# A change to a kernel

A Trainium2 kernel in Tile. Each change is traced through the code before it is run; then its result is given, and at the end why.

## The inputs

From the reference program:

~~~python
D_MODEL = 1024
BATCH = 1
SEQ = 256
DEPTH = 2
F32 = jnp.float32
CTX_LEN = 256
GRID_W = 64
HEAD_DIM = 64
GROUP_WIDTH = D_MODEL // 4
BLOCK = 128
NORM_EPS = 1e-6
ROPE_BASE = 10000.0
SWA_HEADS = GROUP_WIDTH // HEAD_DIM
SWA_KV_HEADS = SWA_HEADS // 2
WINDOW = 128
RET_HEADS = GROUP_WIDTH // HEAD_DIM
RET_CHUNK = 128
DIFF_HEADS = GROUP_WIDTH // HEAD_DIM
DIFF_DIM = HEAD_DIM // 2
LRU_WIDTH = GROUP_WIDTH
LRU_BLOCKS = 4
LRU_BLOCK = LRU_WIDTH // LRU_BLOCKS
CONV_WIDTH = 4
LRU_C = 8.0
D_FF = 2816
N_EXPERTS = 8
TOP_K = 2
D_FF_EXPERT = 3584
PROJ_WIDTHS = (
    SWA_HEADS * HEAD_DIM, SWA_KV_HEADS * HEAD_DIM, SWA_KV_HEADS * HEAD_DIM,
    RET_HEADS * HEAD_DIM, RET_HEADS * HEAD_DIM, RET_HEADS * HEAD_DIM, RET_HEADS * HEAD_DIM,
    DIFF_HEADS * 2 * DIFF_DIM, DIFF_HEADS * 2 * DIFF_DIM, DIFF_HEADS * HEAD_DIM,
    LRU_WIDTH, LRU_WIDTH)
D_IN = sum(PROJ_WIDTHS)
kernel_name = 'hybrid_parallel_heads_dit_block'
~~~

The reference program's inputs, by name, type and shape:

~~~text
x: float32 [1, 256, 1024]
c: float32 [1, 1024]
ctx: float32 [1, 256, 1024]
c_ctx: float32 [1024]
w_ada: float32 [2, 1024, 6144]
b_ada: float32 [2, 6144]
g_norm1: float32 [2, 1024]
g_norm2: float32 [2, 1024]
w_in: float32 [2, 1024, 2816]
w_out: float32 [2, 1024, 1024]
attn_sink: float32 [2, 4]
ret_decay_logit: float32 [2, 2, 4]
ret_gn: float32 [2, 256]
diff_lambda: float32 [2, 4, 32]
diff_gn: float32 [2, 256]
conv_w: float32 [2, 4, 256]
conv_b: float32 [2, 256]
lru_wa: float32 [2, 2, 4, 64, 64]
lru_ba: float32 [2, 2, 256]
lru_wx: float32 [2, 2, 4, 64, 64]
lru_bx: float32 [2, 2, 256]
lru_lambda: float32 [2, 2, 256]
ffn_w1: float32 [1, 1024, 2816]
ffn_w3: float32 [1, 1024, 2816]
ffn_w2: float32 [1, 2816, 1024]
moe_router: float32 [1, 1024, 8]
moe_w1: float32 [1, 8, 1024, 3584]
moe_w3: float32 [1, 8, 1024, 3584]
moe_w2: float32 [1, 8, 3584, 1024]
final_norm: float32 [1024]
~~~

## The kernel

This version passes the check below. Parts that the changes do not touch are left out, as marked.

~~~python
import math
from contextlib import ExitStack, nullcontext
import numpy as np
import concourse.bass as bass
import concourse.tile as tile
from concourse import mybir
F32 = mybir.dt.float32
F32R = mybir.dt.float32r
I32 = mybir.dt.int32
U32 = mybir.dt.uint32
AF = mybir.ActivationFunctionType
ALU = mybir.AluOpType
AX = mybir.AxisListType
PSUM = bass.MemoryType.PSUM
P = 128
D = 1024
KT = D // P
NL = 256
NT = 512
HD = 64
WINDOW = 128
EPS = 1e-6
FF = 2816
NF = FF // P
HF = NF // 2
NE = 8
# ... lines 27 to 35 stand in the diff
NEG = -1e30
GELU_C = math.sqrt(2.0 / math.pi)
_LC = {}
_off = 0
for _l in range(2):
    for _n, _w in (("b_ada", 48), ("g1", 8), ("g2", 8), ("retgn", 2), ("diffgn", 2), ("convw", 8),
                   ("convb", 2), ("ba", 4), ("bx", 4), ("lam", 4), ("sink", 4), ("dec", 8), ("dl", 128)):
        _LC[_l, _n] = (_off, _w)
        _off += _w
for _n, _w in (("final", 8), ("c", 16), ("eps", 1)):
    _LC[0, _n] = (_off, _w)
    _off += _w
NCST = _off
_TA = {n: i * P for i, n in enumerate(("ident", "ones", "half", "r64", "r32"))}
# ... lines 50 to 56 stand in the diff
class Net:
    def __init__(self, ctx, tc, I, out):
        self.ctx, self.tc, self.nc, self.I, self.out = ctx, tc, tc.nc, I, out
        nc = self.nc
        self.uid = 0
        self.const = ctx.enter_context(tc.tile_pool(name="const", bufs=1))
        self.cst = self.const.tile([P, NCST], F32, name="cst")
        self.tab = self.const.tile([P, NTA], F32, name="tab")
        self.X = self.const.tile([P, KT, NT], F32, name="X")
        self.mod = [self.const.tile([P, 48, 2], F32, name=f"mod{l}") for l in range(2)]
        self.amp = [[self.const.tile([P, KT, 2], F32, name=f"amp{l}{i}") for i in range(2)] for l in range(2)]
        self.sc = self.const.tile([P, KT, 32], F32, name="sc")
        nc.sync.dma_start(self.cst, I["cst"])
        nc.sync.dma_start(self.tab, I["tab"])
        for h in range(2):
            nc.sync.dma_start(self.X[:, 4 * h:4 * h + 4], I["xT"][:, 4 * h:4 * h + 4])
        self.nr = [0, 0]
# ... lines 74 to 80 stand in the diff
    def nm(self, s):
        self.uid += 1
        return f"{s}_{self.uid}"
    def c(self, name, l=0, i=None, n=1):
        o, w = _LC[l, name]
        return self.cst[:, o:o + w] if i is None else self.cst[:, o + i:o + i + n]
    def t(self, name, n=P):
        if name in _TR:
            return self.tabr[:, _TR[name]:_TR[name] + n]
        return self.tab[:, _TA[name]:_TA[name] + n]
    def stile(self, tag, dt, base, i):
        n = self.nr[i]
        self.nr[i] += 1
        more = self.extra[1 + i] if self.extra else 0
        own = n % (base + more) >= base
        pool, bufs, t = (self.extra[0], more, tag + "x") if own else (self.stream, base, tag)
        return pool, dict(tag=t, bufs=bufs)
    def dq(self):
        self.ndq += 1
        return self.nc.scalar if self.ndq <= 8 and self.ndq % 2 else self.nc.sync
    def raw(self, src, n=2048):
        pool, kw = self.stile("raw", F32, 3, 0)
        t = pool.tile([P, 2048], F32, name=self.nm("raw"), **kw)
        self.dq().dma_start(t[:, :n], src)
        return t
    def wtile(self, name):
        pool, kw = self.stile("w", F32R, 3, 1)
        return pool.tile([P, 2048], F32R, name=self.nm(name), **kw)
    def split(self, t, n=2048, step=1024):
        if self.wide:
            hi, lo = self.wtile("whi"), self.wtile("wlo")
# ... lines 112 to 121 stand in the diff
            m = min(step, n - c)
            w = self.wtile("w")
            hi, lo = w[:, :1024], w[:, 1024:]
            self.nc.scalar.activation(hi[:, :m], t[:, c:c + m], AF.Copy)
            self.nc.vector.tensor_sub(lo[:, :m], t[:, c:c + m], hi[:, :m].bitcast(F32))
            out.append((hi, lo))
        return out
    def weights(self, src, n=2048, step=1024):
        return self.split(self.raw(src, n), n, step)
    def to_parts(self, hi, lo, src):
        self.nc.scalar.activation(hi, src, AF.Copy)
        return self.nc.vector.tensor_sub(lo, src, hi.bitcast(F32))
    def mm3(self, out, lhi, llo, rhi, rlo, first, last):
        mm = self.nc.tensor.matmul
        mm(out, llo, rhi, start=first, stop=False)
# ... lines 137 to 148 left out
    def ada(self, l, g, scratch):
        nc = self.nc
        st = {}
        def step(k):
            if k == 0:
                st["ps"] = self.ps.tile([P, 512], F32, tag="ada", name=self.nm("ada"), bufs=1)
            w = self.raw(self.I["ada"][l, g, k])
# ... lines 156 to 176 left out
    def ada_first(self, b, scratch):
        nc = self.nc
        ps = self.ps.tile([P, 512], F32, tag="ada", name=self.nm("ada"), bufs=1)
        for h in range(2):
            w = self.raw(self.I["ada0"][b, h])
# ... lines 182 to 190 left out
        nc.vector.reduce_sum(r, pt.rearrange("p (c j r) -> p c r j", j=4, r=32)[:, :, 0:2], AX.X)
# ... lines 192 to 198 left out
    def tick(self, n=1):
        for _ in range(n):
            if self.bg:
                self.bg.pop(0)()
    def mcol(self, l, i, k, s):
        return self.mod[l][:, i * 8 + k, s:s + 1]
    def squares(self, k, n, pool):
        nc = self.nc
        sq = pool("nsq" if k else "nacc")
        nc.scalar.activation(sq[:, :n], self.X[:, k, :n], AF.Square)
# ... lines 209 to 236 left out
    def modulate(self, l, i, n, hhi, hlo, r, k, tmp):
        nc = self.nc
        y = tmp()
        for s in range(n // NL):
            c = slice(s * NL, (s + 1) * NL)
            a, b = self.amp[l][i][:, k, s:s + 1], self.mcol(l, 3 * i, k, s)
            nc.vector.scalar_tensor_tensor(y[:, c], self.X[:, k, c], a, r[:, c], ALU.mult, ALU.mult)
            nc.scalar.activation(hhi[:, k, c], y[:, c], AF.Identity, bias=b)
            nc.vector.scalar_tensor_tensor(hlo[:, k, c], y[:, c], b, hhi[:, k, c].bitcast(F32), ALU.add, ALU.subtract)
    def mixers(self, l, r=None):
        nc, tc, I = self.nc, self.tc, self.I
        full = l == 0
        nq = NT if full else NL
        with ExitStack() as cx:
            mp = cx.enter_context(tc.tile_pool(name=f"mix{l}", bufs=1))
# ... lines 252 to 256 left out
            mk = {"o": lambda: mp.tile([P, KT, NT], F32, tag="o", name=self.nm("o")),
                  "V": lambda: mp.tile([P, 4, 640], F32, tag="V", name=self.nm("V"))}
            mk["o"]()
            mk["V"]()
            self.T("first", "qk")
            steps = [self.vproj(l, ch, hhi, hlo) for ch in range(2)]
            if not full:
                next(steps[0])
# ... lines 265 to 274 left out
            for b in range(4):
                if l == 0 and b < 3:
                    self.ada_first(b + 1, self.T)
                if b == 0 and full:
                    next(steps[0])
                for k in (2 * b, 2 * b + 1):
                    self.modulate(l, 0, NT, hhi, hlo, r, k, lambda: self.T("y", "qk"))
                if b == 3:
                    if not full:
                        self.tick()
                    o, V = mk["o"](), mk["V"]()
                    steps[0].send(V)
                else:
                    next(steps[0])
            nc.scalar.activation(bd[:, 0, :1], hlo[:, KT - 1, :1].bitcast(F32), AF.Copy)
            nc.scalar.activation(self.tm[:, :1], hlo[:, KT - 1, :1].bitcast(F32), AF.Copy)
            nc.sync.dma_start(bd, I["lrubd"][l])
            nc.sync.dma_start(self.tm, I["tabm"])
            for _ in range(4):
                next(steps[1])
            steps[1].send(V)
            cols = self.small(l)
            def proj(w, i, n):
                hi, lo = w[i]
                ps = self.ps.tile([P, 512], F32, tag="mm", name=self.nm("pp"))
                for k in range(KT):
                    s = slice(k * P, (k + 1) * P)
                    self.mm3(ps[:, :n], hi[:, s], lo[:, s], hhi[:, k, :n], hlo[:, k, :n], k == 0, k == KT - 1)
                return ps
            def pair(j, n):
                w = self.weights(I["win"][l, j])
                self.tick(TICKS[l][0][j])
                return [proj(w, i, n) for i in range(2)]
            lx = [self.lru_in(l, j, ps) for j, ps in enumerate(pair(0, NT))]
# ... lines 309 to 319 left out
            w = self.weights(I["wink"][l], 1024)
# ... lines 321 to 325 left out
            for k in range(KT):
                self.to_parts(ohi[:, k, :nq], olo[:, k, :nq], o[:, k, :nq])
            for j in range(4):
                w = self.weights(I["wout"][l, j])
                for i in range(2):
                    m = 2 * j + i
                    hi, lo = w[i]
                    ps = self.ps.tile([P, 512], F32, tag="mm", name=self.nm("po"))
                    for k in range(KT):
                        s = slice(k * P, (k + 1) * P)
                        self.mm3(ps[:, :nq], hi[:, s], lo[:, s], ohi[:, k, :nq], olo[:, k, :nq], k == 0, k == KT - 1)
# ... lines 337 to 342 left out
    def vproj(self, l, ch, hhi, hlo):
# ... lines 344 to 346 left out
        for k0 in range(0, KT, 2):
            if k0 % 4 == 0:
                w = self.weights(self.I["winv"][l, ch, k0 // 4], 1280, 640)
            V = yield
            hi, lo = w[k0 // 2 % 2]
            for tt in range(4):
                ts = slice(tt * P, (tt + 1) * P)
                for k in (k0, k0 + 1):
                    ws = slice((k - k0) * 320, (k - k0 + 1) * 320)
                    mm(pv[tt][:, :320], hhi[:, k, ts], lo[:, ws], start=k == 0, stop=False)
                    mm(pv[tt][:, :320], hhi[:, k, ts], hi[:, ws], start=False, stop=False)
                    mm(pv[tt][:, :320], hlo[:, k, ts], hi[:, ws], start=False, stop=k == KT - 1)
# ... lines 359 to 361 left out
    def residual(self, l, i, m, ps, n):
        for s in range(n // NL):
            sl = slice(s * NL, (s + 1) * NL)
            self.nc.vector.scalar_tensor_tensor(self.X[:, m, sl], ps[:, sl], self.mcol(l, i, m, s),
                                                self.X[:, m, sl], ALU.mult, ALU.add)
    SLOTS = dict(qk=10, a=8, p=5, pt=3, n=3, hn=2)
# ... lines 368 to 389 left out
    def small(self, l):
# ... lines 391 to 411 left out
        nc.vector.reduce_sum(lam[:, 0:2], dl2, AX.X)
# ... lines 413 to 523 left out
    def transpose_p(self, ps, nk):
        nc = self.nc
        out = []
        for i0 in range(0, nk, 2):
            pt = self.ps.tile([P, 512], F32, tag="tp", name=self.nm("ptp"))
            for hd, p in enumerate(ps):
# ... lines 530 to 536 left out
    def blocks(self, full):
        return [(0, 0, 4), (P, 0, 4)] + ([(2 * P, NL, 2), (3 * P, NL, 2)] if full else [])
    def pv(self, po, q0, k0, nk, pts, V, vcols):
        for i in range(nk):
            for hd, vcol in enumerate(vcols):
# ... lines 542 to 544 left out
    def diff(self, l, q, k, V, cols, o, full):
        nc = self.nc
        n = NT if full else NL
        for j in range(2):
            po = self.ps.tile([P, 512], F32, tag="acc", name=self.nm("do"), bufs=1)
            for q0, k0, nk in self.blocks(full):
                w = nk * P
                pw = []
                for h in (2 * j, 2 * j + 1):
                    pm = []
                    mx = self.S("mx", 8, 6)
                    for m in range(2):
# ... lines 557 to 560 left out
                        nc.vector.reduce_max(mx[:, m:m + 1], ps[:, :w], AX.X, negate=True)
# ... lines 562 to 578 left out
    def swa(self, l, q, k, V, cols, o, full):
# ... lines 580 to 582 left out
        for j in range(2):
            po = self.ps.tile([P, 512], F32, tag="acc", name=self.nm("ao"), bufs=1)
            r = j * HD
            for bi, (q0, k0, nk) in enumerate(self.blocks(full)):
                w = nk * P
                pw = []
                for h in (2 * j, 2 * j + 1):
# ... lines 590 to 597 left out
                    nc.vector.reduce_max(mx[:, 0:1], ps[:, :w], AX.X)
# ... lines 599 to 609 left out
    def retention(self, l, q, k, g, V, cols, o, full):
# ... lines 611 to 613 left out
        for i in range(3):
            t = self.T("dist")[:, :384]
            nc.sync.dma_start(t, self.I["dist"][:, i])
            dist.append(t)
        for j in range(2):
            po = self.ps.tile([P, 512], F32, tag="acc", name=self.nm("ro"), bufs=1)
            for h in (2 * j, 2 * j + 1):
# ... lines 621 to 623 left out
                for qs, keys in [(0, ((0, 0), (1, 0), (2, 1), (3, 1)))] + ([(NL, ((2, 0), (3, 0)))] if full else []):
                    for i, (kt, tb) in enumerate(keys):
# ... lines 626 to 641 left out
    def ffn(self, l):
        nc, I = self.nc, self.I
        with self.tc.tile_pool(name="ffn", bufs=1) as fp:
            hhi = self.hp.tile([P, KT, NT], F32R, tag="hhi", name="fhhi")
            hlo = self.hp.tile([P, KT, NT], F32R, tag="hlo", name="fhlo")
            self.extra = (fp, 2, 2)
# ... lines 648 to 655 left out
            for hf in range(2):
# ... lines 657 to 659 left out
                while f < HF:
                    nf = 2 if f == 0 else 1
                    w = [self.weights(I["ffn13"][hf * HF + f + i]) for i in range(nf)]
                    pss = [[self.ps.tile([P, 512], F32, tag=t, name=self.nm("pf")) for t in ("mm", "sc")] for _ in range(nf)]
# ... lines 664 to 666 left out
                    for i, q, k in todo:
                        hi, lo = w[i][q]
                        s = slice(k * P, (k + 1) * P)
                        self.mm3(pss[i][q], hi[:, s], lo[:, s], hhi[:, k, :], hlo[:, k, :], k == 0, k == KT - 1)
                    for i in range(nf):
# ... lines 672 to 674 left out
                        self.to_parts(uhi[:, f + i, :], ulo[:, f + i, :], u)
                    f += nf
                    self.tick()
                for m in range(KT):
                    w = self.weights(I["ffn2"][hf, m], HF * P)
                    ps = self.ps.tile([P, 512], F32, tag=("mm", "sc")[m % 2], name=self.nm("pf2"))
                    for f in range(HF):
                        hi, lo = w[f // 8]
                        s = slice(f % 8 * P, (f % 8 + 1) * P)
                        self.mm3(ps, hi[:, s], lo[:, s], uhi[:, f, :], ulo[:, f, :], f == 0, f == HF - 1)
# ... lines 685 to 689 left out
    def route_start(self, l):
        nc, rp = self.nc, self.rp
        st = self.rt = {}
        mk = st["mk"] = lambda name, shape, dt=F32: rp.tile(shape, dt, name=name)
        st["tab"] = mk("tabs", [P, NTS])
        st["rw"] = mk("rw", [P, KT, NE])
        nc.sync.dma_start(st["tab"], self.I["tabs"])
        nc.sync.dma_start(st["rw"], self.I["router"])
        bias = mk("rbias", [P, NE])
        def step(half):
# ... lines 700 to 706 left out
            for tt in range(2):
                nc.scalar.activation(self.X[:, 4 * half:4 * half + 4, NL + tt * P:NL + (tt + 1) * P],
                                     pt.rearrange("p (k c) -> p k c", k=4), AF.Copy)
            pb = self.ps.tile([P, 512], F32, tag="ada", name=self.nm("shr"), bufs=1)
            for i in range(4):
                nc.tensor.matmul(pb[:, :NE], sh[:, i * P:(i + 1) * P], st["rw"][:, 4 * half + i], start=i == 0, stop=i == 3)
            if half == 0:
                nc.vector.tensor_copy(bias, pb[:, :NE])
            else:
                nc.vector.tensor_add(bias, bias, pb[:, :NE])
        st["bias"] = bias
        return [lambda: step(0), lambda: step(1)]
    def route_step(self, l, m):
        nc, st = self.nc, self.rt
        x = self.X[:, m, :NL]
        if m == 0:
            st["lg"] = [self.ps.tile([P, 512], F32, tag="tp", name=self.nm("lgt")) for _ in range(2)]
# ... lines 724 to 734 left out
        for tt in range(2):
            zz = z[:, tt * P:(tt + 1) * P]
            nc.tensor.matmul(st["lg"][tt][:, :NE], zz, st["rw"][:, m], start=m == 0, stop=m == KT - 1)
            nc.tensor.transpose(st["zt"][2 * tt + m // 4][:, m % 4 * P:(m % 4 + 1) * P], zz, self.t("ident"))
    def route(self, l):
        nc, st = self.nc, self.rt
        mk = st["mk"]
        tab = st["tab"]
        upper, io8 = tab[:, :P], tab[:, P:P + 8]
# ... lines 744 to 746 left out
        rs = st["rs"] = mk("rrs", [P, 2])
        nc.scalar.activation(rs, ps[:, :2], AF.Sqrt, bias=self.c("eps"), scale=1.0 / D)
        nc.vector.reciprocal(rs, rs)
        M = mk("M", [P, 2, NE])
        gate = mk("gate", [P, 2, NE])
        T2 = range(2)
        lg, mx, fx, w, oh = ([mk(f"{n}{tt}", sh) for tt in T2] for n, sh in (
            ("lgt", [P, NE]), ("mx", [P, 8]), ("fx", [P, 8]), ("w", [P, 4]), ("oh", [P, 2, NE])))
        ix = [mk(f"ix{tt}", [P, 8], U32) for tt in T2]
        for tt in T2:
            nc.vector.scalar_tensor_tensor(lg[tt], st["lg"][tt][:, :NE], rs[:, tt:tt + 1], st["bias"], ALU.mult, ALU.add)
# ... lines 758 to 760 left out
            nc.vector.tensor_scalar(oh[tt][:, 1], io8, fx[tt][:, 1:2], None, ALU.is_equal)
            nc.vector.scalar_tensor_tensor(M[:, tt], io8, fx[tt][:, 0:1], oh[tt][:, 1], ALU.is_equal, ALU.add)
# ... lines 763 to 766 left out
        pm = mk("pm", [P, 2, NE])
        nc.vector.tensor_scalar(pm, M, -4096.0, 4096.0, ALU.mult, ALU.add)
        self.rows(0, M[:, :, 0])
        nc.vector.tensor_add(pm, pm, ps[:, 0:16].rearrange("p (t e) -> p t e", t=2))
        nc.vector.tensor_add(pm[:, 1], pm[:, 1], ps[:, 16:24])
        tot = mk("tot", [P, 2, NE])
        nc.vector.tensor_copy(tot.rearrange("p t e -> p (t e)"), ps[:, 16:32])
        st["top"], st["fx"] = (mx, oh, w), fx
        st["lists"] = tot, pm, gate
        self.spos, self.sgate = ([[v[:, tt, 0:1]] for tt in T2] for v in (pm, gate))
    def rows(self, half, after):
        nc, st = self.nc, self.rt
        late = st["mk"](f"late{half}", [P, 2])
        nc.vector.scalar_tensor_tensor(late, after, 0.0, st["rs"], ALU.mult, ALU.add)
        for tt in range(2):
            xs = self.X[:, 4 * half:4 * half + 4, NL + tt * P:NL + (tt + 1) * P]
            zt = st["zt"][2 * tt + half].rearrange("p (k c) -> p k c", k=4)
            ins = nc.vector.scalar_tensor_tensor(xs, zt, late[:, tt:tt + 1], xs, ALU.mult, ALU.add)
        return ins
    def gates(self):
        nc, st = self.nc, self.rt
        T2 = range(2)
        mx, oh, w = st["top"]
        gate = st["lists"][2]
        for tt in T2:
            nc.vector.tensor_sub(w[tt][:, 0:1], mx[tt][:, 1:2], mx[tt][:, 0:1])
            nc.scalar.activation(w[tt][:, 1:2], w[tt][:, 0:1], AF.Exp)
            nc.vector.tensor_scalar(w[tt][:, 2:3], w[tt][:, 1:2], 1.0, None, ALU.add)
            nc.vector.reciprocal(w[tt][:, 2:3], w[tt][:, 2:3])
            nc.vector.tensor_mul(w[tt][:, 3:4], w[tt][:, 1:2], w[tt][:, 2:3])
            nc.vector.tensor_scalar(oh[tt][:, 0], st["tab"][:, P:P + 8], st["fx"][tt][:, 0:1], w[tt][:, 2:3],
                                    ALU.is_equal, ALU.mult)
            nc.vector.scalar_tensor_tensor(gate[:, tt], oh[tt][:, 1], w[tt][:, 3:4], oh[tt][:, 0], ALU.mult, ALU.add)
# ... lines 800 to 806 stand in the diff
        ln = mk("len", [P, NE])
        nc.vector.tensor_add(ln, tot[:, 0], tot[:, 1])
        nc.vector.tensor_add(key, key, ln)
        kf = key.unsqueeze(1).to_broadcast([P, NE, NE])
        ke = key.unsqueeze(2).to_broadcast([P, NE, NE])
        nc.vector.tensor_tensor(cmp, kf, ke, ALU.is_gt)
        nc.vector.reduce_sum(rank, cmp, AX.X)
        perm = mk("perm", [P, NE, NE])
        nc.vector.tensor_tensor(perm, rank.unsqueeze(1).to_broadcast([P, NE, NE]),
                                io8.unsqueeze(2).to_broadcast([P, NE, NE]), ALU.is_equal)
        def by_slot(name, v):
            tmp = mk(name + "_t", [P, NE, NE])
            nc.vector.tensor_mul(tmp, perm, v.unsqueeze(1).to_broadcast([P, NE, NE]))
            r = mk(name, [P, NE])
            nc.vector.reduce_sum(r, tmp, AX.X)
# ... lines 822 to 833 stand in the diff
                r = by_slot(f"{n}{tt}", v[:, tt])
                at[tt] += [r[:, q:q + 1] for q in range(1, NE)]
    def places(self, s, base, width):
        nc, mo = self.nc, self.mo
        G = mo.tile([P, 2, P], F32, tag="G", name=self.nm("G"), bufs=2)
        sp = mo.tile([P, 4], F32, tag="spb" if s == 1 else "sp", name=self.nm("spb"),
                     bufs=2 if s == 1 else 3)
        for tt in range(2):
            at = self.spos[tt][s]
            if base:
                nc.vector.tensor_scalar(sp[:, tt:tt + 1], at, float(-base), None, ALU.add)
# ... lines 845 to 854 stand in the diff
        else:
            xs = [mo.tile([P, KT, P], F32R, tag=f"x{i}{big}{width if big else ''}", name=self.nm("xg"),
# ... lines 857 to 863 stand in the diff
                for tt in range(2):
                    nc.tensor.matmul(px[:, k * width:(k + 1) * width], self.X[:, kk, NL + tt * P:NL + (tt + 1) * P],
                                     G[:, tt, :width], start=tt == 0, stop=tt == 1)
            v = px.rearrange("p (k c) -> p k c", k=nk)
            sl = slice(part * nk, (part + 1) * nk)
# ... lines 869 to 882 stand in the diff
        for tt in range(2):
            nc.tensor.matmul(pt[:, NL:NL + 1], G[:, tt], self.sgate[tt][s], start=tt == 0, stop=tt == 1)
        self.acopy(GT, pt[:, :NL])
        nc.vector.tensor_copy(sp[:, 2:3], pt[:, NL:NL + 1])
        return xs, GT, sp[:, 2:3]
    def combine(self, l, n, y, GT, gc, last=False):
        nc, mo = self.nc, self.mo
        yh = mo.tile([P, 512], F32R, tag="yh", name=self.nm("yh"), bufs=2)
        yl = mo.tile([P, 512], F32R, tag="yl", name=self.nm("yl"), bufs=2)
        nc.scalar.activation(yh, y, AF.Copy, scale=gc)
        nc.vector.scalar_tensor_tensor(yl, y, gc, yh.bitcast(F32), ALU.mult, ALU.subtract)
        for m2 in range(2):
            pool, tag = (self.hpp, "h") if last else (self.aux, "x")
# ... lines 896 to 903 left out
    def combine_pair(self, l, y, GT, gc, last=False):
        nc, mo = self.nc, self.mo
        yh = mo.tile([P, 512], F32R, tag="yh", name=self.nm("yh"), bufs=2)
        yl = mo.tile([P, 512], F32R, tag="yl", name=self.nm("yl"), bufs=2)
        nc.scalar.activation(yh, y, AF.Copy, scale=gc)
        nc.vector.scalar_tensor_tensor(yl, y, gc, yh.bitcast(F32), ALU.mult, ALU.subtract)
        for n in range(2):
            r = slice(n * 64, (n + 1) * 64)
            for m2 in range(2):
                pool, tag = (self.hpp, "h") if last else (self.aux, "x")
                pc = pool.tile([P, 512], F32, tag=tag, name=self.nm("pc"))
                for i in range(2):
                    ms = slice((2 * m2 + i) * P, (2 * m2 + i + 1) * P)
                    o = pc[:, i * NL:(i + 1) * NL]
                    nc.tensor.matmul(o, yl[r, ms], GT[r], start=True, stop=False)
# ... lines 919 to 927 stand in the diff
                   start=kh + kk == 0, stop=kh == 1 and kk == 3)
    def hidden_pair(self, a):
        nc, mo = self.nc, self.mo
        pt = self.hpp.tile([P, 512], F32, tag="h", name=self.nm("ht"))
        for i in range(4):
            nc.tensor.transpose(pt[:, i * P:(i + 1) * P], a[:, i * P:(i + 1) * P], self.t("ident"))
        v = pt.rearrange("p (f w c) -> p f w c", f=4, w=2)
        h = mo.tile([P, 4, 64], F32, tag="hn", name=self.nm("hn"), bufs=2)
        nc.scalar.activation(h, v[:, :, 0], AF.Silu)
        nc.vector.tensor_mul(h, h, v[:, :, 1])
# ... lines 938 to 944 stand in the diff
                   start=j == 0 and f == 0, stop=j == NCH - 1 and f == 3)
    def up(self, expert, j, wi, kh, blocks, pss):
# ... lines 947 to 953 stand in the diff
            for x, i, kk in todo:
                mm(ps, xs[x][:, 4 * kh + kk], ws[kk // 2][i][:, kk % 2 * 512:(kk % 2 + 1) * 512],
                   start=kh == 0 and (x, i, kk) == todo[0], stop=kh == 1 and (x, i, kk) == todo[-1])
    def hidden(self, acts):
        nc, mo = self.nc, self.mo
        parts = []
        for a in acts:
            pt = self.hpp.tile([P, 512], F32, tag="h", name=self.nm("ht"))
            hh = mo.tile([P, 4, P], F32R, tag="hh", name=self.nm("hh"), bufs=2)
            if len(a) == 1:
                for i in range(4):
                    nc.tensor.transpose(pt[:, i * P:(i + 1) * P], a[0][:, i * P:(i + 1) * P], self.t("ident"))
                hl = mo.tile([P, 4, P], F32R, tag="hl", name=self.nm("hl"), bufs=2)
                self.to_parts(hh, hl, pt.rearrange("p (f c) -> p f c", f=4))
                parts.append((hh, hl))
            else:
# ... lines 970 to 973 left out
                m = mo.tile([P, 256], F32, tag="nm", name=self.nm("nm"), bufs=1)
                nc.scalar.activation(m, pt[:, :256], AF.Silu)
                nc.vector.tensor_mul(m, m, pt[:, 256:])
                self.to_parts(hh[:, :, :64], hh[:, :, 64:], m.rearrange("p (f c) -> p f c", f=4))
                parts.append((hh,))
# ... lines 979 to 985 stand in the diff
            todo.sort(key=lambda t: (t[2], t[0], -t[1]))
            for x, i, f in todo:
                mm(yn, hs[x][:, f], ws[f // 2][i][:, f % 2 * 512:(f % 2 + 1) * 512],
# ... lines 989 to 1004 stand in the diff
            return s, j, self.hidden_pair(acts) if paired(caps[s]) else self.hidden(acts)
        def finish(todo, n):
            s, j, parts = todo
            st = state[s]
            if paired(caps[s]):
                if n:
                    return
                if j == 0:
                    st["y"] = self.ytile()
                self.down_pair(order[s], j, parts, st["y"])
                if j == NCH - 1:
                    self.combine_pair(l, st["y"], *st["blocks"][0][1:], last=s == steps[-1][0])
                return
            if len(st["blocks"]) == 1:
                if j == n == 0:
                    st["y"] = [self.ytile() for _ in range(2)]
                self.down(order[s], j, n, parts, lambda b: st["y"][n], j == 0, j == NCH - 1)
                if j == NCH - 1:
                    self.combine(l, n, st["y"][n], *st["blocks"][0][1:], last=s == steps[-1][0])
                return
            ys = []
            def temp(b):
                ys.append(self.ytile())
                return ys[b]
            if j == n == 0:
                st["acc"] = [mo.tile([P, D], F32, tag="yacc", name=self.nm("yacc"), bufs=2) for _ in parts]
            self.down(order[s], j, n, parts, temp, True, True)
            for acc, y, b in zip(st["acc"], ys, st["blocks"]):
                c = acc[:, n * 512:(n + 1) * 512]
                if j == 0:
                    nc.vector.tensor_copy(c, y)
                else:
                    nc.vector.tensor_add(c, c, y)
                if j == NCH - 1:
                    self.combine(l, n, c, *b[1:])
        for i, (s, j) in enumerate(steps):
            start(s)
            blocks = state[s]["blocks"]
# ... lines 1043 to 1045 left out
            end = i == len(steps) - 1
            if paired(caps[s]):
                ps = self.hpp.tile([P, 512], F32, tag="h", name=self.nm("ph"))
                x = blocks[0][0][0]
                self.up_pair(order[s], j, 0, x, ps)
                if todo and not end:
                    finish(todo, 0)
                self.up_pair(order[s], j, 1, x, ps)
                a = mo.tile([P, 512], F32, tag="act", name=self.nm("act"), bufs=4)
                self.acopy(a, ps)
                if todo:
                    if end:
                        finish(todo, 0)
                    finish(todo, 1)
                todo = (s, j, a)
                if i + 3 < len(steps):
                    start(steps[i + 3][0])
                continue
            pss = []
            for kh in range(2):
                self.up(order[s], j, 0, kh, blocks, pss)
            for ps, b in zip(pss, blocks):
                a = mo.tile([P, 512], F32, tag="act", name=self.nm("act"), bufs=4)
# ... lines 1069 to 1071 left out
            self.up(order[s], j, 1, 0, blocks, pss)
            if todo and not end:
                finish(todo, 0)
            self.up(order[s], j, 1, 1, blocks, pss)
            for a, ps, b in zip(acts, pss, blocks):
                if len(b[0]) > 1:
                    nc.vector.tensor_mul(a[0], a[0], ps)
                else:
                    a.append(mo.tile([P, 512], F32, tag="act", name=self.nm("act"), bufs=4))
                    nc.vector.tensor_copy(a[1], ps)
            if todo:
                if end:
                    finish(todo, 0)
                finish(todo, 1)
            todo = (s, j, acts)
# ... lines 1087 to 1128 stand in the diff
                n = nc.values_load(self.ci[0:1, s:s + 1], min_val=0, max_val=NL)
                with tc.If(n > 0):
                    self.slots(l, [(s, j) for j in range(NCH)], order, ((P,),) * NE, OVER[s])
            self.finish()
    def finish(self):
        nc, mo = self.nc, self.mo
        mk = lambda name: mo.tile([P, 2, NL], F32, tag="act", name=self.nm(name), bufs=4)
        pc = self.ytile()
        for k in range(0, KT, 2):
            sq = mk("fq")
            nc.scalar.activation(sq, self.X[:, k:k + 2, :NL], AF.Square)
            if k == 0:
                d = self.const.tile([P, 8], F32, tag="rs", name=self.nm("rs"), bufs=2)
                nc.scalar.activation(d[:, :1], sq[:, 0, :1], AF.Sqrt)
            for i in range(2):
                nc.tensor.matmul(pc[:, :NL], self.t("ones"), sq[:, i], start=k + i == 0, stop=k + i == KT - 1)
        r = mk("fr")[:, 0]
        nc.scalar.activation(r, pc[:, :NL], AF.Sqrt, bias=self.c("eps"), scale=1.0 / D)
        nc.vector.reciprocal(r, r)
        for k in range(0, KT, 2):
            o = mk("fo")
            for i in range(2):
                nc.vector.scalar_tensor_tensor(o[:, i], self.X[:, k + i, :NL], self.c("final", 0, k + i), r,
                                               ALU.mult, ALU.mult)
            nc.sync.dma_start(self.out[:, k:k + 2], o)
def backbone(ctx, tc, I, out, stop=None, dump=None):
    net = Net(ctx, tc, I, out)
    net.rp = ctx.enter_context(tc.tile_pool(name="route", bufs=1))
    net.stream = ctx.enter_context(tc.tile_pool(name="stream", bufs=2))
    p = ExitStack()
    net.ps = p.enter_context(tc.tile_pool(name="psg", bufs=2, space=PSUM))
    with tc.tile_pool(name="hp", bufs=1) as net.hp:
        net.silu_c()
        net.mixers(0)
        if stop == 0:
            tc.nc.sync.dma_start(dump, net.X)
# ... lines 1165 to 1167 left out
        net.extra = None
        if stop == 1:
            tc.nc.sync.dma_start(dump, net.X)
# ... lines 1171 to 1173 left out
        if stop == 2:
            tc.nc.sync.dma_start(dump, net.X)
# ... lines 1176 to 1181 left out
def _constants():
    f = np.float32
    i = np.arange(P)
    tab = np.zeros((P, NTA), f)
    tr = np.zeros((P, NTR), f)
    ts = np.zeros((P, NTS), f)
    tab[:, _TA["ident"]:][:, :P] = np.eye(P)
    tab[:, _TA["ones"]:][:, :P] = 1.0
    tab[:, _TA["half"]:][:, :2] = (i[:, None] // HD) == np.arange(2)[None, :]
    ts[:, :P] = i[:, None] < i[None, :]
    tr[:, _TR["iota"]:][:, :P] = i[None, :]
    for name, d in (("r64", 64), ("r32", 32)):
        r = np.zeros((P, P), f)
        for o in range(P):
            if o % d < d // 2:
                r[o + d // 2, o] = -1.0
            else:
                r[o - d // 2, o] = 1.0
        tab[:, _TA[name]:][:, :P] = r
    tr[:, _TR["iota64"]:][:, :P] = i[None, :] % 64
# ... lines 1202 to 1208 stand in the diff
    def put(name, ang, rep):
        tm[:, _TM["cos" + name]:][:, :NL] = np.tile(np.cos(ang).astype(f).T, (rep, 1))
        tm[:, _TM["sin" + name]:][:, :NL] = np.tile(np.sin(ang).astype(f).T, (rep, 1))
    def axial(dim):
        row = np.repeat(np.arange(NL // 64, dtype=f), 64)
        col = np.tile(np.arange(64, dtype=f), NL // 64)
# ... lines 1215 to 1224 left out
    return tab, tr, ts, tm, dist
def layout(inputs):
# ... lines 1227 to 1253 left out
    r["tab"], r["tabr"], r["tabs"], r["tabm"], r["dist"] = _constants()
# ... lines 1255 to 1272 left out
    for g, name in enumerate(("lru_wa", "lru_wx")):
# ... lines 1274 to 1284 left out
    r["router"] = np.ascontiguousarray(a["moe_router"][0].reshape(KT, P, NE).transpose(1, 0, 2))
    moe = np.empty((NE, NCH, 6, P, 2048), f)
    for i, name in enumerate(("moe_w1", "moe_w3")):
        m = a[name][0].reshape(NE, 2, 4, P, NCH, 512).transpose(0, 4, 1, 3, 2, 5)
        moe[:, :, 2 * i:2 * i + 2] = m.reshape(NE, NCH, 2, P, 2048)
    m = a["moe_w2"][0].reshape(NE, NCH, 4, P, 2, 512).transpose(0, 1, 4, 3, 2, 5)
    moe[:, :, 4:6] = m.reshape(NE, NCH, 2, P, 2048)
    r["moe"] = moe
    return r
def kernel(**inputs):
# ... lines 1295 to 1297 left out
    arrays, I = {}, {}
    for name, v in layout(inputs).items():
        arrays[f"in_{name}"] = v
        I[name] = nc.dram_tensor(f"in_{name}", v.shape, mybir.dt.from_np(v.dtype), kind="ExternalInput").ap()
    out = nc.dram_tensor("out_0", (P, KT, NL), F32, kind="ExternalOutput").ap()
    with tile.TileContext(nc) as tc, ExitStack() as ctx:
        backbone(ctx, tc, I, out)
# ... lines 1305 to 1307 left out
~~~

## The check

Each version is built for the chip and then run in the instruction-level simulator with its race detector on. The run must end, and the outputs must be finite and agree with the reference within bounds. A version can fail by a data race, a semaphore race, a deadlock, NaN or inf, wrong values, a read of memory that it has not written, or a refusal by the build. The simulator fills memory that was never written with NaN and refuses most reads of bytes that still belong to an earlier tile. Tile gives a tile its slot at its first write; tiles of one tag take their slots in the order in which the code first writes them, while other ready work may be reordered; a deadlock over slots is found when the kernel is built.

## Change 1, to the kernel above

~~~diff
--- before.py
+++ after.py
@@ -27,9 +27,12 @@
 FE = 3584
 NCH = FE // 512
 CAPS = ((128,), (128, 64), (128,), (128,), (64,), (64,), (64,), (64,))
-ORDER = ((0, 4), (7, 1), (0, 2), (7, 1), (0, 1), (7, 1), (2, 3), (7, 1), (2, 3), (7, 1), (2, 1), (3, 2), (7, 1), (3, 3),
-         (7, 1), (3, 2), (1, 1), (4, 3), (1, 1), (4, 3), (1, 1), (4, 1), (5, 2), (1, 1), (5, 3), (1, 1), (5, 2), (6, 1),
-         (1, 1), (6, 3), (1, 1), (6, 3))
+SHORT = ((64,), (128, 64), (128,), (64,), (64,), (64,), (64,), (64,))
+ORDER = ((0, 7), (4, 3), (1, 1), (4, 4), (1, 1), (5, 4), (1, 1), (5, 3), (2, 7), (6, 1), (1, 1), (6, 4), (1, 1),
+         (6, 2), (3, 7), (7, 2), (1, 1), (7, 3), (1, 1), (7, 2))
+ORDER_SHORT = ((0, 3), (1, 1), (0, 3), (2, 1), (0, 1), (3, 2), (1, 1), (3, 3), (2, 1), (3, 2), (4, 1), (1, 1), (4, 3),
+               (2, 1), (4, 3), (1, 1), (5, 3), (2, 1), (5, 3), (1, 1), (5, 1), (6, 2), (2, 1), (6, 3), (1, 1), (6, 2),
+               (7, 1), (2, 1), (7, 3), (1, 1), (7, 1), (2, 1), (7, 2))
 OVER = tuple(sum(c) for c in CAPS)
 def paired(caps):
     return caps == (64,)
@@ -50,7 +53,7 @@
 NTA = P * len(_TA)
 _TR = {n: i * P for i, n in enumerate(("iota", "iota64", "fold"))}
 NTR = P * len(_TR)
-NTS = P + 24
+NTS = P + 32
 _TM = {"ma": 0, "mb": P, "cosA": 256, "sinA": 512, "cosR": 768, "sinR": 1024, "cosD": 1280, "sinD": 1536}
 NTM = 1792
 TICKS = (((0,) * 8, 0, 1, 1), ((0,) * 8, 0, 1, 2))
@@ -74,7 +77,7 @@
         self.bg = []
         self.extra = None
         self.wide = 0
-        self.nw = 0
+        self.pre = {}
         self.ndq = 0
     def acopy(self, o, i):
         self.nc.scalar.activation(o, i, AF.Copy)
@@ -112,10 +115,7 @@
             for c in range(0, n, self.wide):
                 c = slice(c, c + self.wide)
                 self.nc.scalar.activation(hi[:, c], t[:, c], AF.Copy)
-                self.nw += 1
-                at = self.urgent if self.nw <= 2 else self.urgent2 if self.nw <= 5 else None
-                with self.tc.issue_after(at) if at else nullcontext():
-                    self.nc.vector.tensor_sub(lo[:, c], t[:, c], hi[:, c].bitcast(F32))
+                self.nc.vector.tensor_sub(lo[:, c], t[:, c], hi[:, c].bitcast(F32))
             return [(hi[:, c:c + step], lo[:, c:c + step]) for c in range(0, n, step)]
         out = []
         for c in range(0, n, step):
@@ -800,7 +800,8 @@
     def rank(self):
         nc, st = self.nc, self.rt
         mk, tab = st["mk"], st["tab"]
-        io8, low, over = tab[:, P:P + 8], tab[:, P + 8:P + 16], tab[:, P + 16:P + 24]
+        io8, low = tab[:, P:P + 8], tab[:, P + 8:P + 16]
+        over, short = tab[:, P + 16:P + 24], tab[:, P + 24:P + 32]
         tot, pm, gate = st["lists"]
         key, cmp, rank = mk("key", [P, NE]), mk("cmp", [P, NE, NE]), mk("rank", [P, NE])
         nc.vector.tensor_scalar(key, low, 1e-3, None, ALU.mult)
@@ -822,12 +823,13 @@
             return r
         order = by_slot("order", io8)
         count = by_slot("count", ln)
-        self.oi, self.ci = mk("oi", [P, NE], I32), mk("ci", [P, NE + 1], I32)
+        self.oi, self.ci = mk("oi", [P, NE], I32), mk("ci", [P, NE + 2], I32)
         nc.vector.tensor_copy(self.oi, order)
-        more = mk("more", [P, NE + 1])
-        nc.vector.tensor_sub(more[:, :NE], count, over)
-        nc.vector.tensor_scalar(more[:, :NE], more[:, :NE], 0.0, None, ALU.max)
-        nc.vector.reduce_sum(more[:, NE:], more[:, :NE], AX.X)
+        more = mk("more", [P, NE + 2])
+        for c, v in ((NE + 1, short), (NE, over)):
+            nc.vector.tensor_sub(more[:, :NE], count, v)
+            nc.vector.tensor_scalar(more[:, :NE], more[:, :NE], 0.0, None, ALU.max)
+            nc.vector.reduce_sum(more[:, c:c + 1], more[:, :NE], AX.X)
         nc.vector.tensor_copy(self.ci, more)
         for n, v, at in (("sp", pm, self.spos), ("sg", gate, self.sgate)):
             for tt in range(2):
@@ -845,10 +847,10 @@
                 at = sp[:, tt:tt + 1]
             nc.vector.tensor_scalar(G[:, tt], self.t("iota" if width == P else "iota64"), at, None, ALU.is_equal)
         return G, sp
-    def gather(self, s, base, width, first=None, whole=False):
+    def gather(self, s, base, width, first=False, whole=False):
         nc, mo, aux = self.nc, self.mo, self.aux
         big = "b" if s == 1 else ""
-        G, sp = first or self.places(s, base, width)
+        G, sp = self.places(s, base, width)
         GT = mo.tile([P, NL], F32R, tag="GT" + big, name=self.nm("GT"), bufs=2 if big else 3)
         if whole:
             xs = [mo.tile([P, KT, 64], F32, tag="xn", name=self.nm("xn"), bufs=2)]
@@ -857,7 +859,7 @@
                           bufs=1 if big else 2) for i in range(2 if width == P else 1)]
         nk = 512 // width
         for part in range(KT // nk):
-            pool, tag = (aux, "x") if part == 0 or not first else (self.hpp, "h")
+            pool, tag = (self.hpp, "h") if part and first else (aux, "x")
             px = pool.tile([P, 512], F32, tag=tag, name=self.nm("px"))
             for k in range(nk):
                 kk = part * nk + k
@@ -869,14 +871,9 @@
             if whole:
                 self.acopy(xs[0][:, sl], v)
             elif width == P:
-                ins = self.to_parts(xs[0][:, sl], xs[1][:, sl], v)
-                if first and part == 1:
-                    self.urgent2 = ins.ins
+                self.to_parts(xs[0][:, sl], xs[1][:, sl], v)
             else:
                 self.to_parts(xs[0][:, sl, :64], xs[0][:, sl, 64:], v)
-        if first:
-            with self.tc.issue_after(self.urgent):
-                self.gates()
         pt = aux.tile([P, 512], F32, tag="x", name=self.nm("gt"))
         for tt in range(2):
             nc.tensor.transpose(pt[:, tt * P:(tt + 1) * P], G[:, tt], self.t("ident"))
@@ -919,9 +916,13 @@
                     nc.tensor.matmul(o, yh[r, ms], GT[r], start=False, stop=True)
                 for i in range(2):
                     self.residual(l, 5, 4 * n + 2 * m2 + i, pc[:, i * NL:(i + 1) * NL], NL)
+    def part(self, expert, j, i):
+        if isinstance(expert, int) and (j, i) in self.pre:
+            return self.pre.pop((j, i))
+        return self.raw(self.I["moe"][expert, j, i])
     def up_pair(self, expert, j, kh, x, ps):
         mm = self.nc.tensor.matmul
-        ws = [self.raw(self.I["moe"][expert, j, 2 * wi + kh]) for wi in range(2)]
+        ws = [self.part(expert, j, 2 * wi + kh) for wi in range(2)]
         for kk in range(4):
             for wi in range(2):
                 mm(ps[64 * wi:64 * wi + 64], x[:, 4 * kh + kk], ws[wi][:, kk * 512:(kk + 1) * 512],
@@ -938,7 +939,7 @@
         return h
     def down_pair(self, expert, j, h, y):
         mm = self.nc.tensor.matmul
-        ws = [self.raw(self.I["moe"][expert, j, 4 + n]) for n in range(2)]
+        ws = [self.part(expert, j, 4 + n) for n in range(2)]
         for f in range(4):
             for n in range(2):
                 mm(y[64 * n:64 * n + 64], h[:, f], ws[n][:, f * 512:(f + 1) * 512],
@@ -947,7 +948,7 @@
         mm = self.nc.tensor.matmul
         if kh == 0:
             pss += [self.hpp.tile([P, 512], F32, tag="h", name=self.nm("ph")) for _ in blocks]
-        ws = self.weights(self.I["moe"][expert, j, 2 * wi + kh])
+        ws = self.split(self.part(expert, j, 2 * wi + kh))
         for ps, (xs, *_) in zip(pss, blocks):
             todo = [(x, i, kk) for x in range(len(xs)) for i in range(2) for kk in range(4) if x + i < 2]
             todo.sort(key=lambda t: (t[2], t[0], -t[1]))
@@ -979,7 +980,7 @@
         return parts
     def down(self, expert, j, n, parts, y, first, last):
         mm = self.nc.tensor.matmul
-        ws = self.weights(self.I["moe"][expert, j, 4 + n])
+        ws = self.split(self.part(expert, j, 4 + n))
         for b, hs in enumerate(parts):
             yn = y(b)
             todo = [(x, i, f) for x in range(len(hs)) for i in range(2) for f in range(4) if x + i < 2]
@@ -989,16 +990,12 @@
                    start=first and (x, i, f) == todo[0], stop=last and (x, i, f) == todo[-1])
     def ytile(self):
         return self.yp.tile([P, 512], F32, tag="y", name=self.nm("y"))
-    def slots(self, l, steps, order, caps, base=0, first=None):
+    def slots(self, l, steps, order, caps, base=0, first=False):
         nc, mo = self.nc, self.mo
         state, todo = {}, None
         def start(s):
-            if s and len(self.spos[0]) == 1:
-                self.rank()
-            if s not in order:
-                order[s] = nc.values_load(self.oi[0:1, s:s + 1], engines=[mybir.EngineType.SP], min_val=0, max_val=NE - 1)
             if s not in state:
-                state[s] = dict(blocks=[self.gather(s, base + b * P, w, None if state else first, paired(caps[s]))
+                state[s] = dict(blocks=[self.gather(s, base + b * P, w, first and not state, paired(caps[s]))
                                         for b, w in enumerate(caps[s])])
         def hidden(todo):
             s, j, acts = todo
@@ -1087,42 +1084,50 @@
             if i + 3 < len(steps):
                 start(steps[i + 3][0])
         todo = hidden(todo)
-        self.wide = 1024
         for n in range(2):
             finish(todo, n)
-        self.wide = 2048
     def experts(self, cx, l, ps):
         nc, tc = self.nc, self.tc
         pool = lambda name, bufs, **kw: cx.enter_context(tc.tile_pool(name=name, bufs=bufs, **kw))
         mo = self.mo = pool("moe", 1, reuse_waits="tile")
-        self.extra = (mo, 4, 3)
-        self.wide = 2048
+        self.extra = (mo, 6, 1)
         mk = lambda tag, bufs, shape, dt: mo.tile(shape, dt, tag=tag, name=self.nm("first"), bufs=bufs)
         mk("G", 2, [P, 2, P], F32)
         mk("GT", 3, [P, NL], F32R)
         mk("sp", 3, [P, 4], F32)
+        mk("rawx", 6, [P, 2048], F32)
+        pre = {(i // 6, j): self.raw(self.I["moe"][0, i // 6, j]) for i, j in enumerate((0, 2, 1, 3, 4, 5, 0, 2, 1))}
         mk("x0", 2, [P, KT, P], F32R)
         mk("x1", 2, [P, KT, P], F32R)
         mk("act", 4, [P, 512], F32)
         mk("nm", 1, [P, 256], F32)
-        mk("rawx", 4, [P, 2048], F32)
         self.tabr = mo.tile([P, NTR], F32, name="tabr2")
-        mk("wx", 3, [P, 2048], F32R)
+        mk("wx", 1, [P, 2048], F32R)
         nc.sync.dma_start(self.tabr, self.I["tabr"])
-        first = self.places(0, 0, P)
-        self.urgent = self.rows(1, first[0][:, :, 0]).ins
+        self.rank()
+        self.rows(1, self.rt["lists"][1][:, :, 0])
         ps.close()
         self.yp = pool("yp", 4, space=PSUM, reuse_waits="tile")
         self.hpp = pool("hpp", 3, space=PSUM, reuse_waits="tile")
         self.aux = pool("aux", 1, space=PSUM, reuse_waits="tile")
         order = {0: 0}
-        steps = []
-        nxt = [0] * NE
-        for e, n in ORDER:
-            steps += [(e, nxt[e] + i) for i in range(n)]
-            nxt[e] += n
-        self.slots(l, steps, order, CAPS, first=first)
-        self.finish()
+        for s in range(1, NE):
+            order[s] = nc.values_load(self.oi[0:1, s:s + 1], engines=[mybir.EngineType.SP], min_val=0, max_val=NE - 1)
+        def all_slots(caps, chunks):
+            steps = []
+            nxt = [0] * NE
+            for e, n in chunks:
+                steps += [(e, nxt[e] + i) for i in range(n)]
+                nxt[e] += n
+            assert nxt == [NCH] * NE
+            self.pre = dict(pre)
+            self.slots(l, steps, order, caps, first=True)
+            self.finish()
+        long = nc.values_load(self.ci[0:1, NE + 1:NE + 2], min_val=0, max_val=2 * NL)
+        with tc.If(long > 0) as c:
+            all_slots(CAPS, ORDER)
+        with c.Else():
+            all_slots(SHORT, ORDER_SHORT)
         more = nc.values_load(self.ci[0:1, NE:NE + 1], min_val=0, max_val=2 * NL)
         with tc.If(more > 0):
             for s in range(NE):
@@ -1202,7 +1207,8 @@
     tr[:, _TR["fold"]:][:, :64] = i[:, None] % 64 == np.arange(64)[None, :]
     ts[:, P:P + 8] = np.arange(8)
     ts[:, P + 8:P + 16] = [1e7, 700, 600, 500, 400, 300, 200, 100]
-    ts[:, P + 16:] = OVER
+    ts[:, P + 16:P + 24] = OVER
+    ts[:, P + 24:] = [sum(b) if b != a else 1024 for a, b in zip(CAPS, SHORT)]
     tm = np.zeros((P, NTM), f)
     tm[:, _TM["ma"]:][:, :P] = np.where(i[None, :] <= i[:, None], 0.0, NEG)
     tm[:, _TM["mb"]:][:, :P] = np.where(i[None, :] >= i[:, None], 0.0, NEG)
~~~

### Trace

1. The hunks in order.
- Constants: adds `SHORT` and `ORDER_SHORT`, and rewrites `ORDER`.
- `NTS` grows from P+24 to P+32.
- `self.nw` becomes `self.pre = {}`.
- `split` loses its `issue_after` wrappers.
- `rank` reads a new column group `short`. `ci` and `more` grow to NE+2 columns.
- `gather` takes a boolean `first`. It calls `places` itself and rewrites its PSUM pool choice to the same effect, and it loses `urgent2` and the block that held `self.gates()`.
- `part` is new and is used in `up_pair`, `down_pair`, `up` and `down`.
- `slots` loses the lazy `rank()` and `values_load` calls, and the `wide = 1024` window goes.
- `experts` changes `extra` to (mo, 6, 1) and loads nine raw tiles early. It calls `rank()` and `rows` directly, loads all order registers, and runs two versions under `tc.If`/`Else`.
- `_constants` fills the new table columns.

2. Do the chunk lists cover every expert seven times? `ORDER`: 0 has 7; 4 has 3+4; 5 has 4+3; 2 has 7; 6 has 1+4+2; 3 has 7; 7 has 2+3+2; 1 has seven single entries. `ORDER_SHORT`: 0 has 3+3+1; 3 has 2+3+2; 4 has 1+3+3; 5 has 3+3+1; 6 has 2+3+2; 7 has 1+3+1+2; 1 and 2 have seven singles each. `assert nxt == [NCH] * NE` holds for both.

3. Table widths: `ts[:, P+16:P+24] = OVER` writes 8 columns, and `ts[:, P+24:]` writes P+24 to P+32, also 8. The list comprehension gives 64 for slots 0 and 3, where SHORT differs, and 1024 elsewhere. So `long` is positive exactly when slot 0 or slot 3 holds more than 64 tokens. The branch condition is sound.

4. `more` is [P, 10]. The loop runs c=9 with `short`, then c=8 with `over`. Columns 0 to 7 are overwritten in the second trip, so they end as the overflow counts. The conversion copies 10 columns into the 10-column `ci`. `ci[0:1, NE+1:NE+2]` therefore has a writer.

5. Space: before, `rawx` 4 × 8 KiB plus `wx` 3 × 8 KiB made 56 KiB per partition. Now 6 × 8 plus 1 × 8 gives 56 KiB. `tabs` grows by 32 bytes and the small tiles by a few words. No growth worth a sum.

6. Early weights: nine `raw` calls with base 3 and more 6 cover all nine slots, whatever `nr[0] % 9` is. Keys are (0,0),(0,2),(0,1),(0,3),(0,4),(0,5),(1,0),(1,2),(1,1). In the short branch, step 0 takes 0,2 then 1,3 of chunk 0. Step 1 takes (1,0),(1,2), then `finish` takes (0,4),(0,5), then (1,1), and (1,3) is the first fresh load. Its slot belongs to an already used tile within that branch. The long branch is wi-major: index 0,1,2,3 of chunk 0, then (1,0),(1,1),(1,2),(0,4), and fresh (1,3). All of that is consistent within one branch.

7. Do the two branches together upset the slots? The same nine tiles are read in `If` and again in `Else` through `dict(pre)`. The fresh load of the `If` branch needs one of the nine slots, while the last traced reader of each early tile stands in `Else`. A release that depends on all accessors would then sit behind the load that needs it. Whether the scheduler treats the branches as alternatives is not shown by the printed lines, and the Trainium skill does not say. This stays an open risk of a build deadlock, not a proven one.

8. Removed `self.gates()`: what did it write? `gates` holds the writes to the gate tile: `nc.vector.scalar_tensor_tensor(gate[:, tt], oh[tt][:, 1], w[tt][:, 3:4], oh[tt][:, 0], ALU.mult, ALU.add)`. It also writes `w[tt]` and `oh[tt][:, 0]`. Formerly it was reached from `gather` through `if first:`. Who calls it after the change?
- `rank` is printed whole, and its lines contain no such call.
- `experts` now has `self.rank()` and then `self.rows(1, self.rt["lists"][1][:, :, 0])`, neither of which calls it.
- `rows` writes only `late` and X.
- `route` creates `gate = mk("gate", [P, 2, NE])` and puts it into `st["lists"]`. Lines 763 to 766 there are not printed. They stand between the writes of M and the use of its counts in `ps`, and the weights `w` that a gate value needs are computed only in `gates`.
- Unprinted lines of `backbone` could hold a call, but the version before already made its call in `gather`, so another would have been redundant.

9. Who reads `gate`? First, in `rank`, the loop `for n, v, at in (("sp", pm, self.spos), ("sg", gate, self.sgate))` calls `by_slot("sg0", gate[:, 0])`, whose `nc.vector.tensor_mul(tmp, perm, v...)` reads the eight gate columns of tt=0, then tt=1. Second, `gather` for slot 0 runs `nc.tensor.matmul(pt[:, NL:NL + 1], G[:, tt], self.sgate[tt][s], ...)` with `sgate[tt][0] = gate[:, tt, 0:1]`. Both happen unconditionally, in either branch. With no write to the tile, it has no slot or holds never-written bytes. No data dependence or ordering can supply the missing writer.

10. Are `pm` and `tot`, read by the same moved `rank()`, written? Yes: `nc.vector.tensor_add(pm, pm, ...)` and `nc.vector.tensor_copy(tot..., ps[:, 16:32])` in `route` stand before `experts`. The moved `rank` is fine except for `gate`.

11. `rows(1, ...)` reads `st["zt"]` in PSUM and stands before `ps.close()`. Its `after` operand is `pm[:, :, 0]`, shape [P, 2], matching `late`. `self.urgent` and `self.urgent2` have no printed reader left.

12. PSUM pools: yp 4, hpp 3 and aux 1 make eight banks, as before. The first gather puts later parts in `h` under `if part and first`, and part 0 in `x`. No new bank appears.

13. Weighing: the gate tile losing its only printed writer bites on every schedule, and is first met when `rank` multiplies `perm` by it. The shared early tiles across `If`/`Else` are a possible slot deadlock resting on unseen builder behaviour, so they rank second. The forecast is a read of memory that was never written.

Verdict before the run: it reads memory that it has not written, or goes out of bounds (chance of passing: 7 in 100).

### Result

The version deadlocked.

~~~text
DeadlockException: Deadlock detected!
Tile raw_1147_7587 (needed by I-7588, InstDMACopy from kernel.py::107) is waiting for a slot of tag 'rawx' of pool 'moe' (bufs=6); all of that tag's slots are held by raw_1098_7217, raw_1099_7219, raw_1100_7221, raw_1101_7223, raw_1102_7225, raw_1103_7227.
Tile raw_1173_7740 (needed by I-7741, InstDMACopy from kernel.py::107) is waiting for a slot of tag 'raw' of pool 'stream' (bufs=3); all of that tag's slots are held by raw_1104_7229, raw_1105_7231, raw_1106_7233.
If the tiles on a line above must be live at the same time, raise bufs= for their tag or give some of them another tag.
  line 1309, in kernel: with tile.TileContext(nc) as tc, ExitStack() as ctx:
~~~

## Trying a fix

Step 7 found it. `raw_1098` to `raw_1103` fill `rawx` and `raw_1104` to `raw_1106` fill `raw`: the nine `pre` tiles, read in both branches. `raw_1147` and `raw_1173` need their slots. Four early tiles get their own tag. Step 8's missing `self.gates()` is restored too.

~~~diff
--- before.py
+++ after.py
@@ -1091,11 +1091,15 @@
         pool = lambda name, bufs, **kw: cx.enter_context(tc.tile_pool(name=name, bufs=bufs, **kw))
         mo = self.mo = pool("moe", 1, reuse_waits="tile")
-        self.extra = (mo, 6, 1)
+        self.extra = (mo, 2, 1)
         mk = lambda tag, bufs, shape, dt: mo.tile(shape, dt, tag=tag, name=self.nm("first"), bufs=bufs)
         mk("G", 2, [P, 2, P], F32)
         mk("GT", 3, [P, NL], F32R)
         mk("sp", 3, [P, 4], F32)
-        mk("rawx", 6, [P, 2048], F32)
-        pre = {(i // 6, j): self.raw(self.I["moe"][0, i // 6, j]) for i, j in enumerate((0, 2, 1, 3, 4, 5, 0, 2, 1))}
+        mk("rawx", 2, [P, 2048], F32)
+        pre = {}
+        for j in (0, 2, 1, 3):
+            t = mo.tile([P, 2048], F32, tag="pre", name=self.nm("pre"), bufs=4)
+            self.dq().dma_start(t, self.I["moe"][0, 0, j])
+            pre[0, j] = t
         mk("x0", 2, [P, KT, P], F32R)
         mk("x1", 2, [P, KT, P], F32R)
@@ -1105,4 +1109,5 @@
         mk("wx", 1, [P, 2048], F32R)
         nc.sync.dma_start(self.tabr, self.I["tabr"])
+        self.gates()
         self.rank()
         self.rows(1, self.rt["lists"][1][:, :, 0])
~~~

Four `pre` tiles may stay held across both branches, since no later tile asks for their tag. Fresh loads rotate over three `raw` and two `rawx` slots, whose readers stand in the same branch. Space stays at six 8 KiB tiles in `moe`. Each branch pops all four keys. `gates` now writes `gate` before `rank` reads it. The main risk is a further slot or branch fault that the first deadlock hid. Chance of passing: 76 in 100.

The patched version passed the check.

The run confirms that the patched version builds and passes; it was not run on a chip. The patch cures the slot cycle. It gives up part of the prefetch: five of the nine early loads are now made inside the branches, and 3 + 2 raw slots rotate where nine did. Loading the early tiles at the head of each branch would also keep a tile's readers in one branch, but it would give up the whole prefetch, and no run tried it. No run tested the `self.gates()` hunk alone, so its need is not proven.

## Why change 1 failed

The rule that decides is that a tile's slot is released only after all its accessors, and that a conditional body is scheduled as one unit. The run is consistent with it: the first body cannot end before its fresh load has a slot, and the slot comes free only after the readers in the second body. The earlier kernel had neither `pre` nor a two-way branch that shared tiles, so each raw tile had its readers behind one load and its slot came free in turn.

On a chip. The build stops while the instructions are being ordered, so no program exists and nothing reaches a chip.

The trace in hindsight. Step 7 described this very cycle and then left it as "not a proven one"; step 13 ranked it second. It allowed that the builder might treat the branches as alternatives. The printed code, with the rule that a conditional body is scheduled as one unit, sufficed: nine tiles on nine slots, readers in both bodies, a fresh `raw` in the first, and a release that step 7 itself said depends on all accessors. Step 6 checked each branch alone, and its close, "All of that is consistent within one branch", leaves out readers in the other.

The ranking in step 13 also put the read of an unwritten `gate` ahead of the slot deadlock. The slot deadlock stops the build, before any program runs. The second fault of steps 8 and 9 is likely from the printed lines, but lines 763 to 766 are not printed and no run showed it. The patched version calls `self.gates()` before `self.rank()`, so `gate` is written before it is read there.

To carry over. When tiles loaded before a `tc.If` are read after its body, in the `Else`, count the slots of their tags and look for new tiles of those tags in the body: if such tiles hold every slot, the body waits for a release that comes only after it. Rank such a build-time cycle ahead of any fault that needs a run.
